# A change to a kernel

A Trainium2 kernel in Tile. Each change is traced through the code before it is run; then its result is given, and at the end why.

## The inputs

From the reference program:

~~~python
D_MODEL = 2048
BATCH = 1
SEQ = 1024
DEPTH = 1
DEC_BATCH = 1
DEC_SEQ = 64
PAST_LEN = 128
CHUNK = 64
D_MIX = D_MODEL
D_A = D_MIX // 2
D_B = D_MIX - D_A
SGU_CHUNK = 128
A_HEADS = 8
A_HEAD_DIM = D_A // A_HEADS
B_HEAD_DIM = 64
B_HEADS = D_B // B_HEAD_DIM
LORA_W = 64
LORA_A = 64
N_SHIFT = 3 * D_B + LORA_W + LORA_A
D_PROJ = 3 * D_A + N_SHIFT + D_B
NORM_EPS = 1e-6
LN_EPS = 1e-5
GN_EPS = 64e-5
W_OFFSET = 0.5
kernel_name = "hybrid_gmlp_rwkv7_stream_step"
_first_inputs = setup_inputs
_narrow_inputs = setup_inputs
~~~

The reference program's inputs, by name, type and shape:

~~~text
x_prompt: float32 [1, 1024, 2048]
x_sample: float32 [1, 64, 2048]
state_b_wkv: float32 [1, 1, 16, 64, 64]
state_b_shift: float32 [1, 1, 1, 3200]
norm_g: float32 [1, 2048]
w_in: float32 [1, 2048, 7296]
w_out: float32 [1, 2048, 2048]
sgu_ln_g: float32 [1, 1024]
sgu_ln_b: float32 [1, 1024]
sgu_w: float32 [1, 8, 128, 128]
sgu_b: float32 [1, 8, 128]
shift_mu: float32 [1, 3200]
w0: float32 [1, 1024]
w2: float32 [1, 64, 1024]
a0: float32 [1, 1024]
a2: float32 [1, 64, 1024]
k_k: float32 [1, 1024]
k_a: float32 [1, 1024]
r_k: float32 [1, 16, 64]
gn_g: float32 [1, 1024]
gn_b: float32 [1, 1024]
final_g: float32 [2048]
~~~

## The kernel

This version passes the check below. Parts that the changes do not touch are left out, as marked.

~~~python
from collections import deque
import concourse.bass as bass
import concourse.tile as tile
from concourse import mybir
F32 = mybir.dt.float32
F16 = mybir.dt.float16
BF16 = mybir.dt.bfloat16
I32 = mybir.dt.int32
AF = mybir.ActivationFunctionType
ALU = mybir.AluOpType
AX = mybir.AxisListType
PSUM = bass.MemoryType.PSUM
DRAM = bass.MemoryType.DRAM
NP, NS = 1024, 64
NT = NP + NS
D = 2048
KT = 16
NB = 57
NPAIR = 8
NCH = 17
KAPPA = 0.6065306597126334
NORM_EPS = 1e-6
LN_EPS = 1e-5
GN_EPS = 64e-5
UW = 1112
NU = 11
MG = ((0, 364), (364, 364), (728, 360))
TG = ((0, 512), (512, 512), (1024, 64))
PASSES = ((0, 0), (0, 1), (1, 0))
V_MU, V_W0, V_A0, V_KK, V_KA, V_RK, V_GG, V_GB, V_SH, V_NG = 0, 25, 33, 41, 49, 57, 65, 73, 81, 106
NV = 122
HALF = ((0, 1, 2, 3, 4, 5, 6, 8), (7, 9, 10, 11, 12, 13, 14, 15))
MIXPOS = {m: (half, j) for half in range(2) for j, m in enumerate(HALF[half])}
HEADS = ((0, 0, 0), (64, 17, 15))
PE, DV, AC, PO, DM = range(5)
def next_stage(gen):
    for w in gen:
        if w == "stage":
            return
        yield w
class Builder:
    def __init__(self, tc, sb, ps_main, ps_big, ps_sm, ps_y, dram, a):
        self.tc, self.nc, self.a = tc, tc.nc, a
        self.ps_main, self.ps_big, self.ps_sm, self.ps_y = ps_main, ps_big, ps_sm, ps_y
        self.side = []
        self.clk = [0.0] * 5
        self.func = None
        t = lambda shape, dt, name: sb.tile(shape, dt, name=name)
        self.big = t([128, KT * NT], F32, "bigt")
        bh = self.big[:].bitcast(F16)
        self.h = [bh[:, i * KT * NT:(i + 1) * KT * NT].rearrange("p (k t) -> p k t", k=KT) for i in range(2)]
# ... lines 52 to 55 left out
        o = 0
        self.MK = wk[:, o:o + 4352].rearrange("p (e c) -> p e c", c=128); o += 4352
        self.AR = wk[:, o:o + 2176].rearrange("p (c s t) -> p c s t", s=2, t=64); o += 2176
        self.KBt = wk[:, o:o + 2176].rearrange("p (c f) -> p c f", f=128); o += 2176
        self.VS = wk[:, o:o + 2176].rearrange("p (c f) -> p c f", f=128); o += 2176
        self.KB = wk[:, o:o + 2176].rearrange("p (c s t) -> p c s t", s=2, t=64)
        self.zslot = [wk[:, o:o + UW], wk[:, o + UW:o + 2 * UW]]
        w3 = wk[:, 9216:11264].bitcast(F16)
# ... lines 64 to 76 left out
        self.hw = t([128, 2, NT], F16, "hwt")
        self.scm = t([128, NT], BF16, "scm")
        self.vec = t([128, NV], F32, "vec")
        self.omu = t([128, 25], F32, "omu")
        self.mst = t([128, 25], F32, "mst")
        self.nkk = t([128, 8], F32, "nkk")
        self.oka = t([128, 8], F32, "oka")
        self.sh = t([128, 2, 25], F32, "sht")
        self.pc = [t([128, NCH], F32, f"pc{i}") for i in range(2)]
        self.st0 = [t([128, 64], F32, f"st0_{i}") for i in range(2)]
        self.S = [t([128, 64], F32, f"S{i}") for i in range(3)]
        self.t1 = [t([128, 64], F32, f"t1_{i}") for i in range(2)]
        self.sar = [t([128, 64], F32, f"sar{i}") for i in range(2)]
        self.eps = t([128, 3], F32, "eps")
        self.sc = [t([128, 8], F32, f"sc{i}") for i in range(3)]
        self.sci = [t([128, 4], I32, f"sci{i}") for i in range(3)]
        self.sc16 = [t([128, 2], BF16, f"sc16{i}") for i in range(3)]
        self.xs = t([128, 9, 4], F32, "xs")
        self.ssm = t([128, 2, 8], F32, "ssm")
        self.pwf = t([128, 8, 8], F32, "pwf")
        self.pwi = t([128, 8, 4], I32, "pwi")
        self.pw16 = t([128, 8, 8], BF16, "pw16")
        self.lns = t([128, 2, 6], F32, "lns")
        self.lnm = t([128, 9, 4], F32, "lnm")
        self.gst = t([128, 8, 2, 4], F32, "gst")
        self.gss = t([64, 1, 2, 4], F32, "gss")
        self.yns = t([64, 128], F32, "yns")
        self.fsq = t([128, 8, 8], F32, "fsq")
        self.frs = t([128, 8, 3], F32, "frs")
        self.f_d = dram.tile([8, 128, NT], F32, name="f_d")
        self.mix_d = dram.tile([16, 128, NT], F32, name="mix_d")
# ... lines 108 to 114 left out
    @property
    def now(self):
        return self.clk[PE]
    def fin(self, eng, cost, dep=None):
        t = max(self.clk[eng], self.clk[PE] if dep is None else dep) + cost
        self.clk[eng] = t
        return t + 200
    def alloc(self):
        return self.ufree.popleft()
    def galloc(self, reserve=0):
        while len(self.ufree) <= reserve:
            yield
        return self.ufree.popleft()
    def free(self, *ids):
        self.ufree.extend(ids)
    def U(self, i, w=NT):
        return self.u[i][:, 0:w]
    def add(self, gen, front=False):
        if front:
            self.side.insert(0, [0, gen])
        else:
            self.side.append([0, gen])
    def poll(self):
        self.npoll += 1
        assert self.npoll < 60000, [(g.__name__, g.gi_frame.f_lineno) for _, g in self.side]
        for it in list(self.side):
            if it[0] > self.now:
                continue
            try:
                w = next(it[1])
                it[0] = self.now + 400 if w is None else w
            except StopIteration:
                self.side.remove(it)
    def spin(self):
        self.clk[PE] += 300
        self.poll()
    def wait(self, *flags):
        while any(f not in self.flags for f in flags):
            yield
    @staticmethod
    def width(ap):
        n = 1
        for s in ap.shape[1:]:
            n *= s
        return n
    def act(self, out, in_, func, scale=1.0, bias=0.0, accum=None, dep=None):
        kw = {} if accum is None else {"accum_out": accum}
        self.nc.scalar.activation(out, in_, func, bias=bias, scale=scale, **kw)
        cost = 230 + self.width(out) / 1.2
        if func not in (AF.Copy, AF.Square, AF.Identity) and func != self.func:
            self.func = func
            cost += 1300
        return self.fin(AC, cost, dep)
    def stt(self, out, in0, s, in1, op0, op1, dep=None):
        self.nc.vector.scalar_tensor_tensor(out, in0, s, in1, op0, op1)
        return self.fin(DV, 120 + self.width(out) / 0.96, dep)
    def tt(self, out, a, b, op, eng=None, dep=None):
        (eng or self.nc.vector).tensor_tensor(out, a, b, op)
        if eng is not None:
            return self.fin(PO, 100 + self.width(out) * 2.2, dep)
        return self.fin(DV, 70 + self.width(out) / 0.96, dep)
    def ts(self, out, a, s1, s2, op0, op1=None, eng=None, dep=None):
        e = eng or self.nc.vector
        if s2 is None:
            e.tensor_scalar(out, a, s1, None, op0)
        else:
            e.tensor_scalar(out, a, s1, s2, op0, op1)
        if eng is not None:
            return self.fin(PO, 150 + self.width(out) * 5, dep)
        return self.fin(DV, 100 + self.width(out) / 1.5, dep)
    def copy(self, out, a, dep=None):
        self.nc.vector.tensor_copy(out, a)
        return self.fin(DV, 70 + self.width(out) / 0.96, dep)
    def vtr(self, out, a, dep=None):
        self.nc.vector.transpose(out, a)
        return self.fin(DV, 70 + self.width(out) / 0.96, dep)
    def recip(self, out, a, dep=None):
        self.nc.vector.reciprocal(out, a)
        return self.fin(DV, 70 + self.width(out) * 6.3, dep)
    def mm(self, out, lhsT, rhs, start=True, stop=True):
        n = self.width(out)
        k, m = lhsT.shape[0], lhsT.shape[1]
        if lhsT.dtype == F32:
            c = 42 if k <= 32 else n * 4 / 2.4 + 5
            if 32 < k and m <= 64:
                c *= 0.73
        else:
            c = max(n / 2.4 + 3.3, 28)
        self.clk[PE] += c
        self.nc.tensor.matmul(out, lhsT, rhs, start=start, stop=stop)
    def tr(self, out, in_, n=128):
        self.clk[PE] += 112
        self.nc.tensor.transpose(out, in_, self.ident[0:n, 0:n])
    def dma(self, q, out, in_, size=1 << 20):
        q.dma_start(out, in_)
        self.clk[DM] = max(self.clk[DM], self.now) + size / 330.0
        return self.clk[DM] + 2500
    def bigt(self):
        return self.ps_big.tile([128, 512], F32, tag="big", name="bigp")
    def smt(self):
        return self.ps_sm.tile([128, 512], F32, tag="sm", name="smp")
    def vcol(self, base, i):
        return self.vec[:, base + i:base + i + 1]
    def ss_col(self, m):
        half, j = MIXPOS[m]
        return self.ssm[:, half, j:j + 1]
    def pow2(self, src, si, lo, hi):
        V = self.nc.vector
        V.tensor_single_scalar(si[:, 0:1], src.bitcast(I32), 24, ALU.logical_shift_right)
        V.tensor_scalar(si[:, 1:2], si[:, 0:1], -1, hi, ALU.mult, ALU.add)
        V.tensor_scalar(si[:, 2:3], si[:, 0:1], lo, None, ALU.add)
        V.tensor_single_scalar(si[:, 1:3], si[:, 1:3], 23, ALU.logical_shift_left)
        self.fin(DV, 400)
        return si[:, 1:2].bitcast(F32), si[:, 2:3].bitcast(F32)
    def total(self, cols, ones):
        pt = self.smt()
        n = cols.shape[1]
        for j in range(n):
            self.mm(pt[:, 0:1], ones, cols[:, j:j + 1], start=(j == 0), stop=(j == n - 1))
        return pt[:, 0:1]
    def load_consts(self):
        nc, a = self.nc, self.a
        nc.sync.dma_start(self.vec[:], a["vec"])
        nc.gpsimd.dma_start(self.ident[:], a["ident"])
        for i, e in enumerate((NORM_EPS, LN_EPS, GN_EPS)):
            nc.vector.memset(self.eps[:, i:i + 1], e)
        nc.vector.memset(self.ones16[:], 1.0)
        self.act(self.xs[:, 0, 0:1], self.eps[:, 0:1], AF.Sqrt)
    def load_consts2(self):
        nc, a = self.nc, self.a
        q = nc.gpsimd
        q.dma_start(self.mask[:], a["mask"])
        q.dma_start(self.bones[:], a["bones"])
        nc.gpsimd.memset(self.scm[:], 1.0)
        nc.gpsimd.memset(self.scm[:, 0:NT:64], 0.0)
        V = nc.vector
        V.tensor_scalar(self.omu[:], self.vec[:, V_MU:V_MU + 25], -1.0, 1.0, ALU.mult, ALU.add)
        V.tensor_scalar(self.nkk[:], self.vec[:, V_KK:V_KK + 8], -1.0, None, ALU.mult)
        V.tensor_scalar(self.oka[:], self.vec[:, V_KA:V_KA + 8], -1.0, 1.0, ALU.mult, ALU.add)
        V.tensor_tensor(self.mst[:], self.vec[:, V_MU:V_MU + 25], self.vec[:, V_SH:V_SH + 25], ALU.mult)
    def gscale(self):
        f, s16 = self.pwf[:, 0], self.pw16[:, 0]
        self.act(f[:, 2:8].bitcast(BF16)[:, 0:12], self.vec[:, V_NG:V_NG + 12], AF.Square, accum=f[:, 0:1])
        self.act(f[:, 2:8].bitcast(BF16)[:, 0:4], self.vec[:, V_NG + 12:V_NG + 16], AF.Square, accum=f[:, 1:2])
        self.nc.vector.tensor_copy(s16[:, 0:2], f[:, 0:2])
        p = self.total(s16[:, 0:2], self.ones16[:])
        self.sg, self.inv_h = self.pow2(p, self.pwi[:, 0], 56, 198)
    def x_load(self, i):
        n = 128 if i < 8 else 64
        self.xarr[i] = self.dma(self.nc.sync, self.xw[i % 4][0:n], self.a["x"][i * 128:i * 128 + n, :])
    def x_stat(self, i):
        n = 128 if i < 8 else 64
        while i not in self.xarr:
            yield
        yield self.xarr[i]
        x = self.xw[i % 4][0:n]
        xs = self.xs[0:n, i, :]
        if i == 0:
            for j in range(2):
                self.act(self.junk[:, 0:1024], x[:, j * 1024:(j + 1) * 1024], AF.Square, accum=xs[:, j:j + 1])
            self.gscale()
            self.tt(xs[:, 0:1], xs[:, 0:1], xs[:, 1:2], ALU.add)
        else:
            yield self.act(self.junk[0:n], x, AF.Square, accum=xs[:, 0:1]) - 400
        f = self.act(xs[:, 1:2], xs[:, 0:1], AF.Sqrt, scale=1.0 / D, bias=self.eps[0:n, 0:1])
        self.nc.vector.reciprocal(xs[:, 2:3], xs[:, 1:2])
        self.ts(xs[:, 3:4], xs[:, 2:3], self.sg[0:n], None, ALU.mult, dep=f)
    def x_scale(self, i, j):
        n = 128 if i < 8 else 64
        x = self.xw[i % 4][0:n, j * 1024:(j + 1) * 1024]
        self.xf[i, j] = self.stt(x, x, self.xs[0:n, i, 3:4], self.u[self.gb[j]][0:n, 0:1024], ALU.mult, ALU.mult)
        return
        yield
# ... lines 288 to 291 left out
        pt = self.bigt() if b % 2 else self.smt()
# ... lines 293 to 305 left out
    def startup(self, jobs):
        W = [self.wprep(jobs[i], i, jobs[3] if i == 0 else None) for i in range(3)]
        S, C, T = self.x_stat, self.x_scale, self.x_split
# ... lines 309 to 331 left out
    def after_x(self):
        yield from self.wait(("x", 8))
        self.free(*self.gb)
        while len(self.ufree) < 7:
            yield
        self.sgu_load()
    def raw_load(self, job, slots=None):
        src = self.a["w_in"][job[1]] if job[0] == "in" else self.a["w_out"][job[1], job[2]]
        if slots is None:
            t = self.dma(self.nc.sync, self.raw[:], src)
            h = [self.raw[:, j * 1024:(j + 1) * 1024] for j in range(2)]
        else:
            h = [self.u[i][:, 0:1024] for i in slots]
            for j in range(2):
                t = self.dma(self.nc.sync, h[j], src[:, j * 1024:(j + 1) * 1024], 1 << 19)
        self.raws[job] = (t, h, slots)
    def wset(self, idx):
        return idx if idx < 3 else {71: 2, 72: 0}.get(idx, (idx - 3) % 2)
    def wprep(self, job, idx, nxt):
        nc = self.nc
        st = self.wset(idx)
# ... lines 353 to 385 left out
    def in_group(self, blk, st, t0, n):
# ... lines 387 to 394 left out
        ps = self.ps_main.tile([128, 512], F32, tag="m", name="mp")
        w = self.wb[st]
        i = 0
        per = 2 if n > 256 else 3
# ... lines 399 to 413 left out
    def z_mix(self, blk, out):
        nc = self.nc
        z = self.zb.pop(blk)
        i = blk - 24
        nc.gpsimd.tensor_copy(self.sh[:, 0, i:i + 1], z[:, 1024:1025])
        nc.gpsimd.tensor_copy(self.sh[:, 1, i:i + 1], z[:, 1088:1089])
        om = self.omu[:, i:i + 1]
        yield self.ts(out, z[:, 1:1 + NT], om, None, ALU.mult)
        f = self.stt(out, z[:, 0:NT], self.vcol(V_MU, i), out, ALU.mult, ALU.add)
        self.stt(out[:, NP:NP + 1], z[:, 1 + NP:2 + NP], om, self.mst[:, i:i + 1], ALU.mult, ALU.add)
        yield f + 150
# ... lines 425 to 454 left out
    def sgu_load(self):
        nc, a = self.nc, self.a
        self.lng, self.lnb, self.sgb, self.wt, *self.fo = (self.alloc() for _ in range(6))
        for s, nm in ((self.lng, "sgu_ln_g"), (self.lnb, "sgu_ln_b"), (self.sgb, "sgu_b")):
            self.dma(nc.sync, self.u[s][:, 0:1024], a[nm].partition_broadcast(128), 1 << 19)
        wt = self.u[self.wt][:, 0:1024]
        self.dma(nc.sync, wt, a["sgu_wt"], 1 << 19)
        wv = wt.rearrange("p (h i) -> p h i", h=8)
        nc.gpsimd.affine_select(wv, wv, [[0, 8], [1, 128]], ALU.is_ge, 0.0, base=0, channel_multiplier=-1)
        self.add(self.lora_scale())
# ... lines 465 to 467 left out
        rows = lambda i: 128 if i < 8 else 64
# ... lines 469 to 500 left out
    def a_load(self, i):
        yield from self.wait("f")
        s = yield from self.galloc(1)
        self.fbuf[i] = s
        self.dma(self.nc.sync, self.U(s), self.f_d[i], 1 << 19)
# ... lines 506 to 511 left out
        yield self.tt(self.U(gu), self.U(gu), self.U(f), ALU.mult, eng=nc.gpsimd)
# ... lines 513 to 518 left out
    def lora_scale(self):
        nc = self.nc
        s = yield from self.galloc()
        L = self.u[s][:, 0:1024]
# ... lines 523 to 535 left out
    def lora_in(self, t):
# ... lines 537 to 543 left out
        yield self.act(self.U(j)[64:128], z[64:128], AF.Square, accum=self.pwf[64:128, 3, 0:1])
        self.free(j)
        yield self.copy(self.pw16[64:128, 3, 0:1], self.pwf[64:128, 3, 0:1])
        p = self.total(self.pw16[64:128, 3, 0:1], self.ones16[64:128, :])
        yield self.now + 200
        sa, ia = self.pow2(p, self.pwi[:, 3], 50, 204)
        yield from self.wait("lws")
        self.linv = [self.pwf[:, 4, 0:1], self.pwf[:, 4, 1:2]]
        self.ts(self.linv[0], self.lws[0][1], 2.0 ** -14, None, ALU.mult)
        yield self.ts(self.linv[1], self.lws[1][1], ia, None, ALU.mult)
        hw = self.hw
        for c in (slice(0, 544), slice(544, NT)):
            f = self.act(hw[0:64, 0, c], z[0:64, c], AF.Copy, scale=16384.0)
            yield self.stt(hw[64:128, 0, c], z[0:64, c], 16384.0, hw[0:64, 0, c], ALU.mult, ALU.subtract, dep=f)
            f = self.act(hw[64:128, 1, c], z[64:128, c], AF.Copy, scale=sa[64:128])
            yield self.stt(hw[0:64, 1, c], z[64:128, c], sa[64:128], hw[64:128, 1, c], ALU.mult, ALU.subtract, dep=f)
        self.free(s)
        self.flags.add("hw")
    def lora(self, half, out, bias):
        for t0, n in TG:
            pt = self.bigt()
            for p in range(2):
                self.mm(pt[:, 0:n], self.lwh[:, half, p, :], self.hw[:, half, t0:t0 + n], start=(p == 0), stop=(p == 1))
            f = self.act(out[:, t0:t0 + n], pt[:, 0:n], AF.Sigmoid, bias=bias, scale=self.linv[half])
            yield f - 500
        yield f
    def front(self, q):
        nc = self.nc
        P = self.pr[q]
        lw = self.lw
        nc.gpsimd.dma_start(self.st0[q % 2][:], self.a["state"][:, q, :])
        for j in range(2):
            f = self.dma(nc.gpsimd, lw[:, j], self.a["lora"][j, :, q * 128:(q + 1) * 128], 1 << 16)
        yield from self.wait("hw")
        yield f + 1000
        for j in range(2):
            f = self.act(self.lwh[:, j, 0], lw[:, j], AF.Copy, scale=self.lws[j][0])
            f = self.stt(self.lwh[:, j, 1], lw[:, j], self.lws[j][0], self.lwh[:, j, 0], ALU.mult, ALU.subtract, dep=f)
        yield f
        c = yield from self.galloc()
        C = self.U(c)
        yield from self.lora(0, C, self.vcol(V_W0, q))
        nc.vector.tensor_tensor_scan(C, self.scm[:], C, 0.0, ALU.mult, ALU.add)
        yield self.fin(DV, 2400)
        p = yield from self.galloc()
        PX = self.u[p][:, 0:NCH * 65].rearrange("p (c t) -> p c t", t=65)
        nc.gpsimd.memset(PX[:, :, 0:1], 1.0)
        v3 = lambda x: x.rearrange("p (c t) -> p c t", t=64)
        Pinv = v3(C)
        yield self.act(PX[:, :, 1:65], Pinv, AF.Exp, scale=-KAPPA)
        yield self.act(C, C, AF.Exp, scale=KAPPA)
        nc.gpsimd.tensor_copy(self.pc[q % 2][:].unsqueeze(2), PX[:, :, 64:65])
        ai = yield from self.galloc()
        aa = self.U(ai)
        yield from self.lora(1, aa, self.vcol(V_A0, q))
        yield from self.wait(("z", 32 + q))
        k = yield from self.galloc()
        K = self.U(k)
        yield from self.z_mix(32 + q, K)
        sq = yield from self.galloc()
        SQ = self.U(sq)
        yield self.act(SQ, K, AF.Square, scale=self.vcol(V_KK, q))
        for t0, n in TG:
            pt = self.bigt()
            self.mm(pt[:, 0:n], self.bones[:], SQ[:, t0:t0 + n])
            f = self.act(SQ[:, t0:t0 + n], pt[:, 0:n], AF.Ln)
            yield f - 300
        yield self.act(SQ, SQ, AF.Exp, scale=-0.5, dep=f)
        yield self.stt(SQ, SQ, 1e12, K, ALU.min, ALU.mult)
        t = yield from self.galloc()
        T = self.U(t)
        yield self.tt(T, SQ, aa, ALU.mult, eng=nc.gpsimd)
        yield self.ts(aa, aa, self.vcol(V_KA, q), self.oka[:, q:q + 1], ALU.mult, ALU.add)
        yield self.tt(K, K, aa, ALU.mult, eng=nc.gpsimd)
        self.free(ai)
        yield from self.wait(("z", 40 + q))
        v = yield from self.galloc()
        V = self.U(v)
        yield from self.z_mix(40 + q, V)
        P["v"] = v
        yield from self.wait(("z", 24 + q))
        r = yield from self.galloc()
        R = self.U(r)
        yield from self.z_mix(24 + q, R)
        yield from self.wait("f")
        if q > 0:
            yield from self.wait(("chain", q - 1))
        self.flags.add(("vt0", q))
        self.add(self.wkv(q), front=True)
        yield self.stt(self.AR[:, :, 0, :], v3(SQ), self.vcol(V_KK, q), PX[:, :, 0:64], ALU.mult, ALU.mult)
        self.free(sq)
        yield self.tt(self.AR[:, :, 1, :], v3(R), PX[:, :, 1:65], ALU.mult)
        self.free(p)
        nk = self.nkk[:, q:q + 1]
        for h in range(2):
            hp = slice(h * 64, h * 64 + 64)
            yield self.stt(self.KB[hp, :, 1 - h, :], v3(T)[hp], nk[hp], Pinv[hp], ALU.mult, ALU.mult)
            f = self.tt(self.KB[hp, :, h, :], v3(K)[hp], Pinv[hp], ALU.mult)
            yield f
        self.free(t, c)
        self.flags.add(("ark", q))
        self.ts(self.rkb[:], self.bones[:], self.vcol(V_RK, q), None, ALU.mult)
        yield self.tt(R, R, K, ALU.mult, eng=nc.gpsimd)
        self.free(k)
        yield from self.wait(("vt", q))
        for t0, n in TG:
            pt = self.bigt()
            self.mm(pt[:, 0:n], self.rkb[:], R[:, t0:t0 + n])
            f = self.tt(V[:, t0:t0 + n], pt[:, 0:n], V[:, t0:t0 + n], ALU.mult)
            yield f - 300
        self.free(r)
        self.flags.add(("bonus", q))
    def wkv(self, q):
        nc = self.nc
        P = self.pr[q]
        AR, KB, MK, KBt, VS = self.AR, self.KB, self.MK, self.KBt, self.VS
        v3 = self.U(P["v"]).rearrange("p (c t) -> p c t", t=64)
        for h in range(2):
            for i in range(2):
                for j in range(2):
                    p, o = h * 64 + i * 32, h * 64 + j * 32
                    yield self.vtr(VS[p:p + 32, :, o:o + 32], v3[o:o + 32, :, i * 32:i * 32 + 32])
        self.flags.add(("vt", q))
        yield from self.wait(("ark", q))
        for c in range(0, NCH, 4):
            m = min(4, NCH - c)
            for h in range(2):
                hp = slice(h * 64, h * 64 + 64)
                pt = self.bigt()
                for r in range(m):
                    self.mm(pt[:, r * 128:(r + 1) * 128], KB[hp, c + r].rearrange("p s t -> p (s t)"),
                            AR[hp, c + r].rearrange("p s t -> p (s t)"))
                e = (17, 0)[h] + c
                f = self.tt(MK[:, e:e + m, :], pt[:, 0:m * 128].rearrange("p (e c) -> p e c", c=128),
                            self.mask[:].unsqueeze(1).to_broadcast([128, m, 128]), ALU.mult)
                yield f - 400
        kf = KB.rearrange("p c s t -> p c (s t)")
        if q < 7:
            for i in range(0, 128, 32):
                for j in range(0, 128, 32):
                    yield self.vtr(KBt[i:i + 32, :, j:j + 32], kf[j:j + 32, :, i:i + 32])
        else:
            for c in range(0, NCH, 4):
                pt = self.bigt()
                m = min(4, NCH - c)
                for r in range(m):
                    self.tr(pt[:, r * 128:(r + 1) * 128], kf[:, c + r, :])
                f = self.act(KBt[:, c:c + m, :], pt[:, 0:m * 128].rearrange("p (c f) -> p c f", f=128), AF.Copy)
                yield f - 300
        self.flags.add(("kbfree", q))
# ... lines 694 to 697 left out
        X = self.u[xi][:, 0:1024].rearrange("p (t s) -> p t s", t=32)
        PR = self.u[pi][:, 0:1024]
        Q1 = self.u[qi][:, 0:1024].rearrange("p (e s) -> p e s", s=32)
        ent = lambda ap: ap.rearrange("p e t -> p t e")
        for p0, e0, c0 in ((0, 0, 0), (32, 0, 32), (64, 2, 0), (96, 2, 32)):
            yield self.vtr(X[p0:p0 + 32], ent(MK[p0:p0 + 32, e0:e0 + 32, c0:c0 + 32]))
        for i in range(1, 31):
            n = 31 - i
            pv = PR[:, 0:n * i].rearrange("p (a b) -> p a b", b=i)
            self.tt(pv, X[:, i + 1:32, i:i + 1].to_broadcast([128, n, i]),
                    X[:, i:i + 1, 0:i].to_broadcast([128, n, i]), ALU.mult)
            f = self.tt(X[:, i + 1:32, 0:i], X[:, i + 1:32, 0:i], pv, ALU.add)
            yield f
        nc.vector.memset(self.u[xi][:, 0:1024:33], 1.0)
        yield self.vtr(ent(Q1), X.rearrange("p t s -> p s t"))
        PT = PR.rearrange("p (e t) -> p e t", t=32)
        f = self.vtr(ent(PT), X)
        yield f
        for p0, e0, l0 in HEADS:
            self.act(MK[p0:p0 + 32, e0:e0 + NCH, 0:32], PT[p0:p0 + 32, l0:l0 + NCH, :], AF.Copy)
            f = self.copy(MK[p0 + 32:p0 + 64, e0:e0 + NCH, 32:64], PT[p0 + 32:p0 + 64, l0:l0 + NCH, :])
        yield max(f, self.clk[AC] + 200)
        for c0, m in ((0, 16), (16, 1)):
            pt = self.bigt()
            for c in range(c0, c0 + m):
                for p0, e0, l0 in HEADS:
                    self.mm(pt[p0 + 32:p0 + 64, (c - c0) * 32:(c - c0) * 32 + 32], MK[p0:p0 + 32, e0 + c, 32:64],
                            Q1[p0:p0 + 32, l0 + c, :])
            for p0, e0, l0 in HEADS:
                z = slice(p0 + 32, p0 + 64)
                f = self.act(PT[z, c0:c0 + m, :], pt[z, 0:m * 32].rearrange("p (e s) -> p e s", s=32), AF.Copy)
        yield f
        for c0, m in ((0, 16), (16, 1)):
            pt = self.bigt()
            for c in range(c0, c0 + m):
                for p0, e0, l0 in HEADS:
                    z = slice(p0 + 32, p0 + 64)
                    self.mm(pt[p0:p0 + 32, (c - c0) * 32:(c - c0) * 32 + 32], PT[z, c, :], MK[z, e0 + c, 32:64])
            for p0, e0, l0 in HEADS:
                f = self.act(MK[p0:p0 + 32, e0 + c0:e0 + c0 + m, 32:64],
                             pt[p0:p0 + 32, 0:m * 32].rearrange("p (e s) -> p e s", s=32), AF.Copy)
        yield f
        self.free(xi, pi, qi)
        self.flags.add(("xfr", q))
        pc = self.pc[q % 2]
        S = None
        yn = yield from self.galloc()
        P["yn"] = yn
        for c in [16] + list(range(16)):
            Sc = self.st0[q % 2][:] if c == 16 else S
            hs = [(slice(h * 64, h * 64 + 64), slice(64 - h * 64, 128 - h * 64), (17, 0)[h] + c) for h in range(2)]
            pa = self.smt()
            for hp, br, e in hs:
                self.mm(pa[br, 0:64], MK[hp, e, 0:64], VS[hp, c, hp], start=True, stop=Sc is None)
            if Sc is not None:
                for hp, br, e in hs:
                    self.mm(pa[br, 0:64], AR[hp, c, 0, :], Sc[hp, :], start=False, stop=True)
            sar = self.sar[c % 2]
            f = self.copy(sar[:], pa[:, 0:64])
            if Sc is not None:
                self.ts(self.t1[c % 2][:], Sc, pc[:, c:c + 1], None, ALU.mult, eng=nc.gpsimd)
            yield f
            pb = self.smt()
            for hp, br, e in hs:
                self.mm(pb[br, 0:64], MK[br, e, 0:64], sar[br, :])
            f = self.act(VS[64:128, c, 0:64], pb[64:128, 0:64], AF.Copy)
            f2 = self.copy(VS[0:64, c, 64:128], pb[0:64, 0:64])
            yield max(f, f2)
            pu = self.smt()
            for h in range(2):
                hp = slice(h * 64, h * 64 + 64)
                self.mm(pu[hp, 0:64], KBt[:, c, hp], VS[:, c, hp])
            Sn = self.S[2] if c == 16 else self.S[c % 2]
            if Sc is not None:
                f = self.stt(Sn[:], pu[:, 0:64], pc[:, c:c + 1], self.t1[c % 2][:], ALU.mult, ALU.add)
            else:
                f = self.ts(Sn[:], pu[:, 0:64], pc[:, c:c + 1], None, ALU.mult)
            if c in (16, 0):
                yb = [self.ps_y.tile([128, 512], F32, tag=f"y{h}", name=f"yps{h}") for h in range(2)]
            rows = slice((c % 2) * 64, (c % 2) * 64 + 64)
            cols = slice((c % 16) // 2 * 64, (c % 16) // 2 * 64 + 64)
            if Sc is not None:
                for h in range(2):
                    hp = slice(h * 64, h * 64 + 64)
                    self.mm(yb[h][rows, cols], AR[hp, c, 1, :], Sc[hp, :], start=True, stop=False)
            for h in range(2):
                self.mm(yb[h][rows, cols], MK[:, (17, 0)[h] + c, 64:128], VS[:, c, h * 64:h * 64 + 64],
                        start=Sc is None, stop=True)
            yield f
            if c == 16:
                nc.gpsimd.dma_start(self.a["o_ss"][q], Sn[:])
                for h in range(2):
                    f = self.copy(self.yns[:, h * 64:h * 64 + 64], yb[h][0:64, 0:64])
                self.add(self.gn_sample(q))
            else:
                S = Sn[:]
        P["yb"] = yb
        nc.gpsimd.dma_start(self.a["o_sp"][q], S)
        self.flags.add(("chain", q))
        self.add(self.post(q), front=True)
    def gn_stat(self, ys, yc, sq, st, n, m):
        nc = self.nc
        b = lambda ap: ap.to_broadcast([n, m, 64])
        for h, y in enumerate(ys):
            nc.vector.tensor_reduce(st[:, :, h, 0:1], y, AX.X, ALU.add)
            self.fin(DV, 80 + m * 64 / 0.96)
        f = self.ts(st[:, :, :, 1:2], st[:, :, :, 0:1], -1.0 / 64, None, ALU.mult)
        yield f
        for h, y in enumerate(ys):
            f = self.tt(yc[:, :, h, :], y, b(st[:, :, h, 1:2]), ALU.add)
            f = self.act(sq[:, :, h, :], yc[:, :, h, :], AF.Square, dep=f)
        yield f
        flat = lambda ap: ap.rearrange("p i h f -> p (i h) f")
        nc.vector.tensor_reduce(flat(st[:, :, :, 2:3]), flat(sq), AX.X, ALU.add)
        yield self.fin(DV, 80 + m * 128 / 0.96)
        f = self.act(st[:, :, :, 3:4], st[:, :, :, 2:3], AF.Sqrt, scale=1.0 / 64, bias=self.eps[0:n, 2:3])
        yield self.recip(st[:, :, :, 3:4], st[:, :, :, 3:4], dep=f)
        yield self.tt(flat(yc), flat(yc), flat(st[:, :, :, 3:4]).to_broadcast([n, 2 * m, 64]), ALU.mult)
    def gn_sample(self, q):
        s = yield from self.galloc()
        y = self.yns[:].rearrange("p (i h f) -> p i h f", i=1, h=2)
        yield from self.gn_stat([y[:, :, h, :] for h in range(2)], y,
                                self.u[s][0:64, 0:128].rearrange("p (i h f) -> p i h f", i=1, h=2), self.gss, 64, 1)
        self.free(s)
        self.flags.add(("yns", q))
    def post(self, q):
        nc = self.nc
        P = self.pr[q]
        BV, yb = self.U(P["v"]), P["yb"]
        s = yield from self.galloc()
        self.flags.add(("ysq", q))
        v4 = lambda x: x[:, 0:1024].rearrange("p (i h f) -> p i h f", h=2, f=64)
        YN, SQ = v4(self.u[P["yn"]][:]), v4(self.u[s][:])
        yield from self.gn_stat([yb[h][:].rearrange("p (i f) -> p i f", f=64) for h in range(2)], YN, SQ,
                                self.gst, 128, 8)
        yield from self.wait(("bonus", q))
        gg = self.vcol(V_GG, q)
        for i in (0, 4):
            pt = self.bigt()
            for r in range(4):
                self.tr(pt[:, r * 128:(r + 1) * 128], YN[:, i + r].rearrange("p h f -> p (h f)"))
            c = slice(i * 128, i * 128 + 512)
            yield self.stt(BV[:, c], pt[:], gg, BV[:, c], ALU.mult, ALU.add)
        pt = self.bigt()
        yield from self.wait(("yns", q))
        self.tr(pt[:, 0:64], self.yns[:], 64)
        yield self.stt(BV[:, NP:NT], pt[:, 0:64], gg, BV[:, NP:NT], ALU.mult, ALU.add)
        yield from self.wait(("gb", q))
        gate = self.gelu_buf.pop(49 + q)
        yield self.stt(BV, BV, self.vcol(V_GB, q), self.U(gate), ALU.add, ALU.mult)
        f = self.act(self.U(s), BV, AF.Square, accum=self.ss_col(8 + q))
        nc.scalar.dma_start(self.mix_d[8 + q], BV)
        yield f
        self.free(s, gate, P["yn"], P["v"])
        self.flags.add(("mix", 8 + q))
    def galloc7(self, staging=False):
        F = self.flags
        while True:
            need = 0 if 56 in self.gelu_buf or ("gb", 7) in F else 1
            if ("mix", 7) not in F:
                need += (23 not in self.gelu_buf) + (7 not in self.fbuf)
            if staging:
                pass
            elif ("xal", 7) not in F:
                need += 3
            elif ("xfr", 7) in F and ("ysq", 7) not in F:
# ... lines 864 to 867 left out
    def mix_prep(self, half, slots):
# ... lines 869 to 880 left out
        for j in range(8):
# ... lines 882 to 896 left out
            R = self.U(stg)
# ... lines 898 to 904 left out
    def mix_stage(self, half):
        for j in range(8):
            while len(self.mstg) >= 2:
                yield
            stg = yield from (self.galloc7(j < 3) if half == 0 else self.galloc())
            self.mstg[half, j] = (stg, self.dma(self.nc.gpsimd, self.U(stg), self.mix_d[HALF[half][j]], 1 << 19))
    def out_mm(self, half, ps, c, t, w, kts, start=True, stop=True):
        mt = self.mixT[half]
        i = 0
        for kt in kts:
            while kt not in mt:
                self.spin()
            for pm, pw in PASSES:
                self.mm(ps[:, c * 256:(c + 1) * 256], mt[kt][pm][:, t * 128:(t + 1) * 128],
                        w[pw][:, kt * 256:(kt + 1) * 256], start=start and i == 0, stop=stop and kt == 7 and pm == 1)
                i += 1
                if i % 4 == 0:
                    self.poll()
    def acc_view(self, g):
        return self.big[:, g * 2048:(g + 1) * 2048].rearrange("p (t n) -> p t n", n=256)
    def out_scale(self, half, st):
        inv = self.sc[st][:, 4:5]
        self.ts(inv, self.sci[st][:, 2:3].bitcast(F32), self.minv[half], None, ALU.mult)
    def out_add(self, g, st, t, nt, ps):
        a = self.acc_view(g)[:, t:t + nt, :]
        while ("acc", g) not in self.flags:
            self.spin()
        return self.stt(a, ps[:, 0:nt * 256].rearrange("p (t n) -> p t n", n=256), self.sc[st][:, 4:5], a,
                        ALU.mult, ALU.add)
    def out_first(self, st):
        w = self.wb[st]
        for t0 in (0, 4):
            ps = [self.ps_main.tile([128, 512], F32, tag="m", name="mp") for _ in range(2)]
# ... lines 938 to 948 left out
    def out_part(self, half, g, st, t, nt):
        ps = self.ps_main.tile([128, 512], F32, tag="m", name="mp")
        for r in range(nt):
            self.out_mm(half, ps, r, t + r, self.wb[st], range(8))
        return self.out_add(g, st, t, nt, ps)
    def out_group(self, half, g, st):
        self.out_scale(half, st)
        for t in range(0, 8, 2):
            if t == 6:
                self.out_sample(g, self.wb[st], self.mixT[half], self.sc[st][:, 4:5])
            f = self.out_part(half, g, st, t, 2)
            if half == 1:
                self.add(self.final(t, 2, g, f))
# ... lines 962 to 974 left out
    def out_sample(self, g, w, mt, inv):
        ps = self.ps_main.tile([128, 512], F32, tag="m", name="mp")
        for j in range(2):
            i = 0
            for kt in range(8):
                for pw, pm in PASSES:
                    self.mm(ps[:, j * 64:(j + 1) * 64], w[pw][:, kt * 256 + j * 128:kt * 256 + j * 128 + 128],
                            mt[kt][pm][:, NP:NT], start=(i == 0), stop=(i == 23))
                    i += 1
        a = self.accs[:, 2 * g:2 * g + 2, :]
        self.stt(a, ps[:, 0:128].rearrange("p (j t) -> p j t", t=64), inv, a, ALU.mult, ALU.add)
    def acc_load(self):
        nc = self.nc
        self.accs = self.big[:, 16384:17408].rearrange("p (j t) -> p j t", t=64)
        yield from self.wait(("mixT", 0))
        for g in range(8):
            self.dma(nc.gpsimd, self.acc_view(g), self.a["x"][0:NP, g * 256:(g + 1) * 256].rearrange("(t p) n -> p t n", p=128))
            if g == 0:
                nc.gpsimd.dma_start(self.accs, self.a["xts"])
            self.flags.add(("acc", g))
            yield self.now + 10000
    def fg_load(self):
# ... lines 997 to 999 left out
        W = self.u[self.fs[1]]
# ... lines 1001 to 1007 left out
        self.flags.add("fg")
    def final(self, t, nt, g, f, last=False):
        nc = self.nc
        yield from self.wait("fg")
# ... lines 1012 to 1036 left out
    def final_s(self):
# ... lines 1038 to 1041 left out
        SQ = self.u[s][:, 0:1024].rearrange("p (j t) -> p j t", t=64)
        W = self.u[w]
# ... lines 1044 to 1046 left out
        pt = self.smt()
# ... lines 1048 to 1053 left out
    def run(self):
# ... lines 1055 to 1099 left out
        for i, job in enumerate(jobs):
# ... lines 1101 to 1121 left out
            else:
# ... lines 1123 to 1127 left out
                if hf == 1 and gi == 0:
                    self.free(*self.mixA)
                    self.add(self.fg_load())
                if i < nj - 3:
# ... lines 1132 to 1137 left out
            self.spin()
def kernel_body(tc, args):
    from contextlib import ExitStack
    with ExitStack() as ctx:
        p = lambda name, bufs, **kw: ctx.enter_context(tc.tile_pool(name=name, bufs=bufs, **kw))
        sb = p("sb", 1)
        pm = p("pm", 2, space=PSUM)
        pb = p("pb", 2, space=PSUM)
        psm = p("psm", 2, space=PSUM)
        psy = p("psy", 1, space=PSUM)
        dram = p("dr", 1, space=DRAM)
        with tc.manual_schedule():
            Builder(tc, sb, pm, pb, psm, psy, dram, args).run()
_OUT = {"o_y": (NP, D), "o_ys": (128, 16, 64), "o_sgu": (64, 1024), "o_sp": (8, 128, 64), "o_ss": (8, 128, 64),
        "o_sh": (128, 50)}
def layout(inputs):
    import numpy as np
    g = lambda n: np.asarray(inputs[n])
    cols = lambda v: v.reshape(-1, 128).T
    c = np.ascontiguousarray
    vec = np.concatenate([cols(g("shift_mu")[0]), cols(g("w0")[0]), cols(g("a0")[0]), cols(g("k_k")[0]),
                          cols(g("k_a")[0]), cols(g("r_k")[0].reshape(-1)), cols(g("gn_g")[0]), cols(g("gn_b")[0]),
                          cols(g("state_b_shift")[0, 0, 0]), cols(g("norm_g")[0])], axis=1)
    w_in = g("w_in")[0].reshape(KT, 128, NB, 128).transpose(2, 1, 0, 3).reshape(NB, 128, 2048)
    w_out = g("w_out")[0].reshape(16, 128, 8, 256)[np.array(HALF)]
# ... lines 1163 to 1180 left out
def kernel(**inputs):
# ... lines 1182 to 1186 left out
    args = {n: nc.dram_tensor(n, v.shape, mybir.dt.from_np(v.dtype), kind="ExternalInput").ap()
            for n, v in arrays.items()}
    for n, shape in _OUT.items():
        args[n] = nc.dram_tensor(n, shape, F32, kind="ExternalOutput").ap()
# ... lines 1191 to 1194 left out
    st = lambda v: c(v.reshape(16, 64, 64).transpose(0, 2, 1)).reshape(1, 1, 16, 64, 64)
# ... lines 1196 to 1200 left out
~~~

## The check

Each version is built for the chip and then run in the instruction-level simulator with its race detector on. The run must end, and the outputs must be finite and agree with the reference within bounds. A version can fail by a data race, a semaphore race, a deadlock, NaN or inf, wrong values, a read of memory that it has not written, or a refusal by the build. The simulator fills memory that was never written with NaN and refuses most reads of bytes that still belong to an earlier tile. Tile gives a tile its slot at its first write; tiles of one tag take their slots in the order in which the code first writes them, while other ready work may be reordered; a deadlock over slots is found when the kernel is built.

## Change 1, to the kernel above

~~~diff
--- before.py
+++ after.py
@@ -31,6 +31,7 @@
 NV = 122
 HALF = ((0, 1, 2, 3, 4, 5, 6, 8), (7, 9, 10, 11, 12, 13, 14, 15))
 MIXPOS = {m: (half, j) for half in range(2) for j, m in enumerate(HALF[half])}
+HP = (slice(0, 64), slice(64, 128))
 HEADS = ((0, 0, 0), (64, 17, 15))
 PE, DV, AC, PO, DM = range(5)
 def next_stage(gen):
@@ -83,10 +84,10 @@
         self.oka = t([128, 8], F32, "oka")
         self.sh = t([128, 2, 25], F32, "sht")
         self.pc = [t([128, NCH], F32, f"pc{i}") for i in range(2)]
-        self.st0 = [t([128, 64], F32, f"st0_{i}") for i in range(2)]
-        self.S = [t([128, 64], F32, f"S{i}") for i in range(3)]
-        self.t1 = [t([128, 64], F32, f"t1_{i}") for i in range(2)]
-        self.sar = [t([128, 64], F32, f"sar{i}") for i in range(2)]
+        self.st0 = [t([128, 128], F32, f"st0_{i}") for i in range(2)]
+        self.S = [t([128, 128], F32, f"S{i}") for i in range(2)]
+        self.t1 = t([128, 64], F32, "t1")
+        self.sar = t([128, 64], F32, "sar")
         self.eps = t([128, 3], F32, "eps")
         self.sc = [t([128, 8], F32, f"sc{i}") for i in range(3)]
         self.sci = [t([128, 4], I32, f"sci{i}") for i in range(3)]
@@ -247,6 +248,8 @@
         q.dma_start(self.bones[:], a["bones"])
         nc.gpsimd.memset(self.scm[:], 1.0)
         nc.gpsimd.memset(self.scm[:, 0:NT:64], 0.0)
+        for s in self.st0 + self.S:
+            nc.gpsimd.memset(s[:], 0.0)
         V = nc.vector
         V.tensor_scalar(self.omu[:], self.vec[:, V_MU:V_MU + 25], -1.0, 1.0, ALU.mult, ALU.add)
         V.tensor_scalar(self.nkk[:], self.vec[:, V_KK:V_KK + 8], -1.0, None, ALU.mult)
@@ -571,7 +574,8 @@
         nc = self.nc
         P = self.pr[q]
         lw = self.lw
-        nc.gpsimd.dma_start(self.st0[q % 2][:], self.a["state"][:, q, :])
+        for hp in HP:
+            nc.gpsimd.dma_start(self.st0[q % 2][hp, hp], self.a["state"][hp, q, :])
         for j in range(2):
             f = self.dma(nc.gpsimd, lw[:, j], self.a["lora"][j, :, q * 128:(q + 1) * 128], 1 << 16)
         yield from self.wait("hw")
@@ -743,93 +747,83 @@
         S = None
         yn = yield from self.galloc()
         P["yn"] = yn
+        Y = self.u[yn][:, 0:1024].rearrange("p (i f) -> p i f", f=128)
+        hs = [(HP[0], HP[1], 17), (HP[1], HP[0], 0)]
         for c in [16] + list(range(16)):
-            Sc = self.st0[q % 2][:] if c == 16 else S
-            hs = [(slice(h * 64, h * 64 + 64), slice(64 - h * 64, 128 - h * 64), (17, 0)[h] + c) for h in range(2)]
-            pa = self.smt()
+            Sc = self.st0[q % 2] if c == 16 else S
+            px = self.ps_y.tile([128, 512], F32, tag="y", name="yps")
+            if Sc is not None:
+                self.mm(px[:, 0:128], AR[:, c].rearrange("p s t -> p (s t)"), Sc[:], start=True, stop=False)
             for hp, br, e in hs:
-                self.mm(pa[br, 0:64], MK[hp, e, 0:64], VS[hp, c, hp], start=True, stop=Sc is None)
+                self.mm(px[0:64, hp], MK[hp, e + c, 0:64], VS[hp, c, hp], start=Sc is None, stop=True)
+            sar = self.sar
+            f = self.act(sar[0:64, :], px[0:64, 64:128], AF.Copy)
+            f2 = self.copy(sar[64:128, :], px[0:64, 0:64])
             if Sc is not None:
-                for hp, br, e in hs:
-                    self.mm(pa[br, 0:64], AR[hp, c, 0, :], Sc[hp, :], start=False, stop=True)
-            sar = self.sar[c % 2]
-            f = self.copy(sar[:], pa[:, 0:64])
-            if Sc is not None:
-                self.ts(self.t1[c % 2][:], Sc, pc[:, c:c + 1], None, ALU.mult, eng=nc.gpsimd)
-            yield f
+                for hp in HP:
+                    self.ts(self.t1[hp, :], Sc[hp, hp], pc[hp, c:c + 1], None, ALU.mult, eng=nc.gpsimd)
+            yield max(f, f2)
             pb = self.smt()
             for hp, br, e in hs:
-                self.mm(pb[br, 0:64], MK[br, e, 0:64], sar[br, :])
+                self.mm(pb[br, 0:64], MK[br, e + c, 0:64], sar[br, :])
             f = self.act(VS[64:128, c, 0:64], pb[64:128, 0:64], AF.Copy)
             f2 = self.copy(VS[0:64, c, 64:128], pb[0:64, 0:64])
             yield max(f, f2)
             pu = self.smt()
-            for h in range(2):
-                hp = slice(h * 64, h * 64 + 64)
+            for hp in HP:
                 self.mm(pu[hp, 0:64], KBt[:, c, hp], VS[:, c, hp])
-            Sn = self.S[2] if c == 16 else self.S[c % 2]
-            if Sc is not None:
-                f = self.stt(Sn[:], pu[:, 0:64], pc[:, c:c + 1], self.t1[c % 2][:], ALU.mult, ALU.add)
-            else:
-                f = self.ts(Sn[:], pu[:, 0:64], pc[:, c:c + 1], None, ALU.mult)
-            if c in (16, 0):
-                yb = [self.ps_y.tile([128, 512], F32, tag=f"y{h}", name=f"yps{h}") for h in range(2)]
-            rows = slice((c % 2) * 64, (c % 2) * 64 + 64)
-            cols = slice((c % 16) // 2 * 64, (c % 16) // 2 * 64 + 64)
-            if Sc is not None:
-                for h in range(2):
-                    hp = slice(h * 64, h * 64 + 64)
-                    self.mm(yb[h][rows, cols], AR[hp, c, 1, :], Sc[hp, :], start=True, stop=False)
-            for h in range(2):
-                self.mm(yb[h][rows, cols], MK[:, (17, 0)[h] + c, 64:128], VS[:, c, h * 64:h * 64 + 64],
-                        start=Sc is None, stop=True)
-            yield f
+            Sn = self.S[c % 2 if c < 16 else 1]
+            for hp in HP:
+                if Sc is not None:
+                    f = self.stt(Sn[hp, hp], pu[hp, 0:64], pc[hp, c:c + 1], self.t1[hp, :], ALU.mult, ALU.add)
+                else:
+                    f = self.ts(Sn[hp, hp], pu[hp, 0:64], pc[hp, c:c + 1], None, ALU.mult)
+            for hp, br, e in hs:
+                self.mm(px[64:128, hp], MK[:, e + c, 64:128], VS[:, c, hp], start=Sc is None, stop=True)
             if c == 16:
-                nc.gpsimd.dma_start(self.a["o_ss"][q], Sn[:])
-                for h in range(2):
-                    f = self.copy(self.yns[:, h * 64:h * 64 + 64], yb[h][0:64, 0:64])
+                self.act(self.yns[:], px[64:128, 0:128], AF.Copy)
+                for h, hp in enumerate(HP):
+                    nc.gpsimd.dma_start(self.a["o_ss"][q, hp], Sn[hp, hp])
                 self.add(self.gn_sample(q))
             else:
-                S = Sn[:]
-        P["yb"] = yb
-        nc.gpsimd.dma_start(self.a["o_sp"][q], S)
+                self.act(Y[(c % 2) * 64:(c % 2) * 64 + 64, c // 2], px[64:128, 0:128], AF.Copy)
+                S = Sn
+            yield f
+        for hp in HP:
+            nc.gpsimd.dma_start(self.a["o_sp"][q, hp], S[hp, hp])
         self.flags.add(("chain", q))
         self.add(self.post(q), front=True)
-    def gn_stat(self, ys, yc, sq, st, n, m):
-        nc = self.nc
-        b = lambda ap: ap.to_broadcast([n, m, 64])
-        for h, y in enumerate(ys):
-            nc.vector.tensor_reduce(st[:, :, h, 0:1], y, AX.X, ALU.add)
-            self.fin(DV, 80 + m * 64 / 0.96)
-        f = self.ts(st[:, :, :, 1:2], st[:, :, :, 0:1], -1.0 / 64, None, ALU.mult)
-        yield f
-        for h, y in enumerate(ys):
-            f = self.tt(yc[:, :, h, :], y, b(st[:, :, h, 1:2]), ALU.add)
-            f = self.act(sq[:, :, h, :], yc[:, :, h, :], AF.Square, dep=f)
-        yield f
+    def gn_stat(self, y, sq, st, n, m):
+        nc = self.nc
         flat = lambda ap: ap.rearrange("p i h f -> p (i h) f")
-        nc.vector.tensor_reduce(flat(st[:, :, :, 2:3]), flat(sq), AX.X, ALU.add)
+        y, sq = flat(y), flat(sq)
+        s = [flat(st[:, :, :, i:i + 1]) for i in range(4)]
+        b = lambda ap: ap.to_broadcast([n, 2 * m, 64])
+        nc.vector.tensor_reduce(s[0], y, AX.X, ALU.add)
+        self.fin(DV, 80 + m * 128 / 0.96)
+        yield self.ts(s[1], s[0], -1.0 / 64, None, ALU.mult)
+        f = self.tt(y, y, b(s[1]), ALU.add)
+        yield self.act(sq, y, AF.Square, dep=f)
+        nc.vector.tensor_reduce(s[2], sq, AX.X, ALU.add)
         yield self.fin(DV, 80 + m * 128 / 0.96)
-        f = self.act(st[:, :, :, 3:4], st[:, :, :, 2:3], AF.Sqrt, scale=1.0 / 64, bias=self.eps[0:n, 2:3])
-        yield self.recip(st[:, :, :, 3:4], st[:, :, :, 3:4], dep=f)
-        yield self.tt(flat(yc), flat(yc), flat(st[:, :, :, 3:4]).to_broadcast([n, 2 * m, 64]), ALU.mult)
+        f = self.act(s[3], s[2], AF.Sqrt, scale=1.0 / 64, bias=self.eps[0:n, 2:3])
+        yield self.recip(s[3], s[3], dep=f)
+        yield self.tt(y, y, b(s[3]), ALU.mult)
     def gn_sample(self, q):
         s = yield from self.galloc()
         y = self.yns[:].rearrange("p (i h f) -> p i h f", i=1, h=2)
-        yield from self.gn_stat([y[:, :, h, :] for h in range(2)], y,
-                                self.u[s][0:64, 0:128].rearrange("p (i h f) -> p i h f", i=1, h=2), self.gss, 64, 1)
+        yield from self.gn_stat(y, self.u[s][0:64, 0:128].rearrange("p (i h f) -> p i h f", i=1, h=2), self.gss, 64, 1)
         self.free(s)
         self.flags.add(("yns", q))
     def post(self, q):
         nc = self.nc
         P = self.pr[q]
-        BV, yb = self.U(P["v"]), P["yb"]
+        BV = self.U(P["v"])
         s = yield from self.galloc()
         self.flags.add(("ysq", q))
         v4 = lambda x: x[:, 0:1024].rearrange("p (i h f) -> p i h f", h=2, f=64)
         YN, SQ = v4(self.u[P["yn"]][:]), v4(self.u[s][:])
-        yield from self.gn_stat([yb[h][:].rearrange("p (i f) -> p i f", f=64) for h in range(2)], YN, SQ,
-                                self.gst, 128, 8)
+        yield from self.gn_stat(YN, SQ, self.gst, 128, 8)
         yield from self.wait(("bonus", q))
         gg = self.vcol(V_GG, q)
         for i in (0, 4):
@@ -1144,7 +1138,7 @@
         pm = p("pm", 2, space=PSUM)
         pb = p("pb", 2, space=PSUM)
         psm = p("psm", 2, space=PSUM)
-        psy = p("psy", 1, space=PSUM)
+        psy = p("psy", 2, space=PSUM)
         dram = p("dr", 1, space=DRAM)
         with tc.manual_schedule():
             Builder(tc, sb, pm, pb, psm, psy, dram, args).run()
~~~

### Trace

1. The hunks, in order.
- `HP`: two partition slices, 0:64 and 64:128.
- `st0` (2 tiles) and `S` (now 2 tiles) become [128,128]; `t1` and `sar` become single [128,64] tiles.
- `load_consts2`: GpSimd memsets of `st0` and `S` to 0.
- `front`: the state is loaded into the diagonal blocks `st0[hp, hp]`.
- `wkv` chain: `pa` and `yb` are replaced by one PSUM tile `px` (tag "y") per chunk; `sar` is filled by a ScalarE and a VectorE copy; `t1`, `Sn` and the state stores go per head; y is copied per chunk into `Y` (slot `yn`) or `yns`.
- `gn_stat`, `gn_sample`, `post`: statistics in place on SBUF; `yb` is gone.
- `psy` gets `bufs=2`.

2. PSUM space. Before: 2+2+2 banks plus tags y0, y1 at one buffer each = 8. After: 2+2+2 plus tag "y" × 2 = 8. It fits. SBUF growth is about 0.25 KiB per partition.

3. State tiles. The new matmul reads `Sc[:]` whole. The off-diagonal blocks are written only by the memset; the DMA and `Sn[hp, hp]` write only diagonal blocks, so the zeros last. The call of `load_consts2` lies in lines left out. With `AR[:, c]` as [128, (s t)=128], the product puts a·S in rows 0:64 and r·S in rows 64:128, head h in columns `hp`; the zero blocks remove the cross-head terms.

4. `S` rotation. c=16 writes `S[1]`, which is then stored to `o_ss`. c=0 has `Sc=None` and writes `S[0]`; c=1 reads `S[0]`, writes `S[1]` (a write after the DMA's read, tracked by Tile); c=15 reads `S[0]`, writes `S[1]`, stored to `o_sp`. Read and write tiles always differ.

5. Written-bits of `px`, trip c=16 (and c=1..15). The Trainium skill's page "PSUM — Partial Sum Buffer" states that a first matmul clears the bits of the whole bank on the quadrants it writes, and that later matmuls add where the bit is set. `mm(px[:, 0:128], ..., start=True)` clears all four quadrants and sets columns 0:128. The two `px[0:64, hp]` and the two `px[64:128, hp]` matmuls have `start=False` and add. By the written bits alone, the sums are right.

6. Trip c=0, all four with `start=True`. The second matmul of each pair clears the bits of the first, not its data, and nothing accumulates afterwards. `px[64:128, ...]` clears quadrants 2 and 3 only. All bytes later read are written.

7. Placement. `sar[0:64] ← px[0:64, 64:128]` is head 1; `sar[64:128] ← px[0:64, 0:64]` is head 0. The old `pa[br]` held head 0 at 64:128 and head 1 at 0:64, which matches. `hs` gives e=17 for head 0 and 0 for head 1, so `e + c` equals the old `(17, 0)[h] + c`. `Y[(c%2)*64:+64, c//2]`: c=0 is rows 0:64, i=0; c=7 rows 64:128, i=3; c=15 rows 64:128, i=7. Columns are (h f), the layout `v4` reads as `YN`; all 128 × 1024 elements get written.

8. Row tiles into one bank. The loop is
`self.mm(px[0:64, hp], MK[hp, e + c, 0:64], VS[hp, c, hp], start=Sc is None, stop=True)`.
First trip: operands start at partition 0, K=64, output `px[0:64, 0:64]`. Second trip: operands start at partition 64, K=64, output `px[0:64, 64:128]`. The Trainium skill's page "TensorE: Matmul & The Clock Gate" states that the row tile follows the operands' start partition, that matmuls in distinct row groups run concurrently, and that matmuls start and end in program order; that order does not keep them from overlapping. So these are two row tiles writing one bank, both in quadrants 0 and 1. Does anything separate them? They are adjacent on TensorE; no `yield`, no other engine's instruction and no wait lies between them. The columns are disjoint, so no data dependency joins them, and Tile gives two TensorE instructions queue order only. The PSUM page states that different row tiles must not access one bank at the same time, and that two such writes into one bank × quadrant raised the collision error at four or more fp32 columns; here each writes 64.

9. Is this new? The old `pa[br, 0:64]` and the kept `pb[br, 0:64]` also use two row tiles, but head 0 writes partitions 64:128 and head 1 writes 0:64: different quadrants. The old `yb[h][rows, cols]` from `AR[hp, ...]` had the same output rows for both row tiles and used a separate tile, hence a separate bank, per head. The change removes exactly that separation. The pair in step 8 is a PSUM bank conflict, met at q=0, c=16, and again on every chunk, whatever the schedule.

10. Other accesses to `px`. `act(sar[0:64], px[0:64, 64:128])` and `copy(sar[64:128], px[0:64, 0:64])` read one bank and the same quadrants from two engines; Tile serialises same-bank pairs of two engines within one tensor, and `px` is one tile. The later `px[64:128, hp]` matmuls use K=128, one row tile, so queue order suffices. The final ScalarE read depends on them.

11. Operands. The PSUM reads are on ScalarE and VectorE; GpSimd's compute in the chain touches only `t1`, `Sc`, `pc` in SBUF. `stt(Sn[hp, hp], pu[hp], pc[hp], t1[hp])` has one PSUM tensor input and all inputs start at the same partition. The copies move 64 partitions from a start of 0 or 64 to a start of 0 or 64, single input. The single `t1` is written by GpSimd in trip c after VectorE read it in trip c−1, a tracked dependency on one tile; `sar` likewise.

12. Slots of tag "y". Trip c+2 reuses the slot of trip c, whose last reader, the copy to `Y`, is issued in trip c. No cycle forms.

13. `gn_stat`. `flat(st[:, :, :, i:i+1])` merges i (step 8) and h (step 4, count 2) into [n, 2m, 1]; `y` becomes [128,16,64] or [64,2,64]. Reduce, centre, square, scale are the same arithmetic, in place on `YN`, which the chain has now filled.

14. Weighing. Values, space and slots hold up. The fault found is step 8: two row tiles writing the same bank and quadrants back to back with no wait. It is present on every schedule and comes in the first chunk of the first pair. The builder might refuse the pair or the detector might not follow row tiles, but the printed lines point to a race report on the `px` bank.

Verdict before the run: it fails with a data race (chance of passing: 27 in 100).

### Result

The version failed with a data race.

~~~text
PsumBankConflict: PSUM bank conflict (core 0): PE WRITE(yps_4521) and the earlier PE WRITE(yps_4521) both use PSUM bank 6, partitions 0-31, and nothing orders them: the earlier instruction is PE instruction #6124 and engine PE is only synchronized with PE instructions through #6020. PSUM collision: two Tensor Engine matmuls from different row tiles (stationary operands at SBUF partitions 0 and 64, tiling mode 64x64) write the same PSUM bank quadrant (partitions 0-63 and 0-63) without ordering. The PE array runs different row tiles of one tiling mode concurrently; on trn2 this is NRT error 1004 (PSUM_COLLISION) at 4 or more fp32 columns per matmul and silently wrong sums at 1-2 columns.
Prior Instruction I-4523 :  PE Matmult out=[dt.float32@yps_4521_set:[[512, 64], [1, 64]]] in=[dt.float32@wk_80_set+10752:[[13104, 64], [1, 64]], dt.float32@wk_80_set+4224:[[13104, 64], [1, 64]]] start_tensor_calc=False stop_tensor_calc=True tile_size=(64, 64) tile_position=(0, 0) 
Current Instruction I-4524 :  PE Matmult out=[dt.float32@yps_4521_set+64:[[512, 64], [1, 64]]] in=[dt.float32@wk_80_set+849472:[[13104, 64], [1, 64]], dt.float32@wk_80_set+840704:[[13104, 64], [1, 64]]] start_tensor_calc=False stop_tensor_calc=True tile_size=(64, 64) tile_position=(64, 0)  update:S[PE_49]+=5
~~~

## Trying a fix

Step 8 found this fault. Matmuls I-4523 and I-4524, with operands at partitions 0 and 64, both write `yps_4521` in PSUM bank 6, partitions 0-63. The repair must give each row tile its own bank; reordering the adjacent matmuls supplies no wait between them.

~~~diff
--- before.py
+++ after.py
@@ -752,12 +752,12 @@
         for c in [16] + list(range(16)):
             Sc = self.st0[q % 2] if c == 16 else S
-            px = self.ps_y.tile([128, 512], F32, tag="y", name="yps")
-            if Sc is not None:
-                self.mm(px[:, 0:128], AR[:, c].rearrange("p s t -> p (s t)"), Sc[:], start=True, stop=False)
-            for hp, br, e in hs:
-                self.mm(px[0:64, hp], MK[hp, e + c, 0:64], VS[hp, c, hp], start=Sc is None, stop=True)
+            px = [self.ps_y.tile([128, 512], F32, tag="y", name=f"yps{h}") for h in range(2)]
+            for h, (hp, br, e) in enumerate(hs):
+                if Sc is not None:
+                    self.mm(px[h][:, 0:64], AR[:, c].rearrange("p s t -> p (s t)"), Sc[:, hp], start=True, stop=False)
+                self.mm(px[h][0:64, 0:64], MK[hp, e + c, 0:64], VS[hp, c, hp], start=Sc is None, stop=True)
             sar = self.sar
-            f = self.act(sar[0:64, :], px[0:64, 64:128], AF.Copy)
-            f2 = self.copy(sar[64:128, :], px[0:64, 0:64])
+            f = self.act(sar[0:64, :], px[1][0:64, 0:64], AF.Copy)
+            f2 = self.copy(sar[64:128, :], px[0][0:64, 0:64])
             if Sc is not None:
                 for hp in HP:
@@ -779,13 +779,14 @@
                 else:
                     f = self.ts(Sn[hp, hp], pu[hp, 0:64], pc[hp, c:c + 1], None, ALU.mult)
-            for hp, br, e in hs:
-                self.mm(px[64:128, hp], MK[:, e + c, 64:128], VS[:, c, hp], start=Sc is None, stop=True)
+            for h, (hp, br, e) in enumerate(hs):
+                self.mm(px[h][64:128, 0:64], MK[:, e + c, 64:128], VS[:, c, hp], start=Sc is None, stop=True)
             if c == 16:
-                self.act(self.yns[:], px[64:128, 0:128], AF.Copy)
                 for h, hp in enumerate(HP):
+                    self.act(self.yns[:, hp], px[h][64:128, 0:64], AF.Copy)
                     nc.gpsimd.dma_start(self.a["o_ss"][q, hp], Sn[hp, hp])
                 self.add(self.gn_sample(q))
             else:
-                self.act(Y[(c % 2) * 64:(c % 2) * 64 + 64, c // 2], px[64:128, 0:128], AF.Copy)
+                for h, hp in enumerate(HP):
+                    self.act(Y[(c % 2) * 64:(c % 2) * 64 + 64, c // 2, hp], px[h][64:128, 0:64], AF.Copy)
                 S = Sn
             yield f
~~~

Two live tiles never share a bank, so the row tiles at 0 and 64 now write different banks. Tag `y` still has two buffers, so the total stays at eight banks. Both are used by one chunk, so the next waits for earlier copies, all issued already; no slot cycle appears. A fault hidden behind this stop, in the in-place statistics or the per-head state writes, remains the main risk; a pass is likely. Chance of passing: 80 in 100.

The patched version passed the check.

The run bears out the cause: with one `px` tile per head, the row tiles write different banks. The patch cures the fault, although the patched version was not run on a chip. It gives up the overlap of two chunks' `px` buffers: both buffers serve one chunk, so the next chunk's writes wait for this one's copies. The shared state matmul and each y copy are split per head. No hunk was tested alone. The try's "must" was too strict: outputs in different quadrants, as the old `pa` had, or a wait between the two writes would also meet the rule.

## Why change 1 failed

The deciding rule comes from the Trainium skill's page "PSUM — Partial Sum Buffer": different row tiles must not write one bank × quadrant at the same time. Before the change, `pa[br, 0:64]` protected this product by sending head 0 to partitions 64:128 and head 1 to 0:64. By that page a chip would be harmed too: 64 fp32 columns exceed the four at which error 1004 was raised (not run).

The trace in hindsight. Step 8 decided it, and the message confirms its row tiles, shared quadrants and missing wait. Step 9 rightly gave different quadrants as the protection of the old `pa[br, 0:64]`. Its sentence that the change removes exactly the per-head banks of `yb` points at the wrong separation: the `AR[hp, ...]` matmuls became one 128-partition matmul, and the failing pair is the old `pa` product, which lost its different quadrants. Giving each head its own bank is nevertheless a sound repair. Step 14's doubts are settled: the build accepted the pair, and the detector follows row tiles. Step 3 rested on the call of `load_consts2`, which is left out. The failing version never reached a comparison of values; the patched version passed one, with the state tiles of steps 3 and 4 and the statistics of step 13 unchanged.

To carry over. When a change moves per-head matmuls into one shared PSUM tile, compare the operand start partitions and output quadrants of each pair that no wait separates. Different row tiles of one tiling mode that write the same bank and quadrant with no wait between them can collide even at disjoint columns.
